# A change to a kernel

A Trainium2 kernel in Tile. Each change is traced through the code before it is run; then its result is given, and at the end why.

## The reference

~~~python
import math
import jax, jax.numpy as jnp
from jax import lax
import numpy as np
D_MODEL = 1024
BATCH = 1
SEQ = 256
DEPTH = 2
N_MIXERS = 2
N_SSD_LAYERS = (DEPTH + 1) // 2
N_SC_LAYERS = DEPTH // 2
RMS_EPS = 1e-5
D_FF = 2816
SSD_EXPAND = 2
SSD_D_INNER = SSD_EXPAND * D_MODEL
SSD_HEAD_DIM = 64
SSD_N_HEADS = SSD_D_INNER // SSD_HEAD_DIM
SSD_N_GROUPS = 4
SSD_HEADS_PER_GROUP = SSD_N_HEADS // SSD_N_GROUPS
SSD_D_STATE = 128
SSD_CONV_W = 4
SSD_CHUNK = 128
SSD_CONV_DIM = SSD_D_INNER + 2 * SSD_N_GROUPS * SSD_D_STATE
SSD_IN_DIM = SSD_D_INNER + SSD_CONV_DIM + SSD_N_HEADS
SSD_DT_MIN = 1e-3
SSD_DT_MAX = 1e-1
SC_CONV_W = 3
kernel_name = "hybrid_ssd_shortconv_macaron"
def rmsnorm(x, w):
    xf = x.astype(jnp.float32)
    inv = lax.rsqrt(jnp.mean(xf * xf, axis=-1, keepdims=True) + RMS_EPS)
    return (xf * inv).astype(x.dtype) * w
def swiglu(h, w_gate, w_up, w_down):
    return (jax.nn.silu(h @ w_gate) * (h @ w_up)) @ w_down
def causal_dwconv(u, w):
    k_w = w.shape[0]
    s = u.shape[1]
    upad = jnp.pad(u, ((0, 0), (k_w - 1, 0), (0, 0)))
    out = upad[:, 0:s] * w[0]
    for k in range(1, k_w):
        out = out + upad[:, k:k + s] * w[k]
    return out
def causal_decay(a_cs):
    t = a_cs.shape[-1]
    seg = a_cs[..., :, None] - a_cs[..., None, :]
    mask = jnp.tril(jnp.ones((t, t), dtype=bool))
    return jnp.exp(jnp.where(mask, seg, -jnp.inf))
def ssd_chunked(x, dt, a, bm, cm):
    b, s = x.shape[0], x.shape[1]
    nc = s // SSD_CHUNK
    G, E, P, L = SSD_N_GROUPS, SSD_HEADS_PER_GROUP, SSD_HEAD_DIM, SSD_CHUNK
    x_dt = x.astype(jnp.float32) * dt[..., None]
    xc = x_dt.reshape(b, nc, L, G, E, P)
    ac = (dt * a).reshape(b, nc, L, G, E).transpose(0, 3, 4, 1, 2)
    bc = bm.astype(jnp.float32).reshape(b, nc, L, G, SSD_D_STATE)
    cc = cm.astype(jnp.float32).reshape(b, nc, L, G, SSD_D_STATE)
    a_cs = jnp.cumsum(ac, axis=-1)
    lmat = causal_decay(a_cs)
    cb = jnp.einsum("bclgn,bcsgn->bgcls", cc, bc)
    y_diag = jnp.einsum("bgcls,bgecls,bcsgep->bclgep", cb, lmat, xc)
    decay_states = jnp.exp(a_cs[..., -1:] - a_cs)
    states = jnp.einsum("bclgn,bgecl,bclgep->bcgepn", bc, decay_states, xc)
    states = jnp.concatenate([jnp.zeros_like(states[:, :1]), states], axis=1)
    chunk_tot = jnp.pad(a_cs[..., -1], ((0, 0), (0, 0), (0, 0), (1, 0)))
    decay_chunk = causal_decay(jnp.cumsum(chunk_tot, axis=-1))
    new_states = jnp.einsum("bgezc,bcgepn->bzgepn", decay_chunk, states)
    prev_states = new_states[:, :-1]
    y_off = jnp.einsum("bclgn,bcgepn,bgecl->bclgep", cc, prev_states, jnp.exp(a_cs))
    return (y_diag + y_off).reshape(b, s, SSD_N_HEADS, P)
def ssd_mixer(h, w_in, conv_w, conv_b, dt_bias, a_log, d_skip, norm_w, w_out):
    b, s, _ = h.shape
    zxbcdt = h @ w_in
    z = zxbcdt[..., :SSD_D_INNER]
    xbc = zxbcdt[..., SSD_D_INNER:SSD_D_INNER + SSD_CONV_DIM]
    dt_raw = zxbcdt[..., SSD_D_INNER + SSD_CONV_DIM:]
    xbc = jax.nn.silu(causal_dwconv(xbc, conv_w) + conv_b)
    gn = SSD_N_GROUPS * SSD_D_STATE
    xs = xbc[..., :SSD_D_INNER].reshape(b, s, SSD_N_HEADS, SSD_HEAD_DIM)
    bm = xbc[..., SSD_D_INNER:SSD_D_INNER + gn].reshape(b, s, SSD_N_GROUPS, SSD_D_STATE)
    cm = xbc[..., SSD_D_INNER + gn:].reshape(b, s, SSD_N_GROUPS, SSD_D_STATE)
    dt = jax.nn.softplus(dt_raw.astype(jnp.float32) + dt_bias.astype(jnp.float32))
    a = -jnp.exp(a_log.astype(jnp.float32))
    y = ssd_chunked(xs, dt, a, bm, cm)
    y = y + xs.astype(jnp.float32) * d_skip.astype(jnp.float32)[:, None]
    y = y.reshape(b, s, SSD_D_INNER)
    g = y * jax.nn.silu(z.astype(jnp.float32))
    gg = g.reshape(b, s, SSD_N_GROUPS, SSD_D_INNER // SSD_N_GROUPS)
    gg = gg * lax.rsqrt(jnp.mean(gg * gg, axis=-1, keepdims=True) + RMS_EPS)
    g = gg.reshape(b, s, SSD_D_INNER).astype(h.dtype) * norm_w
    return g @ w_out
def shortconv_mixer(h, w_in, conv_w, w_out):
    bcu = h @ w_in
    bg = bcu[..., :D_MODEL]
    cg = bcu[..., D_MODEL:2 * D_MODEL]
    u = bcu[..., 2 * D_MODEL:]
    v = causal_dwconv(cg * u, conv_w)
    return (bg * v) @ w_out
def setup_inputs(seed: int = 0) -> dict:
    key = jax.random.key(seed)
    ks = jax.random.split(key, 20)
    f32 = jnp.float32
    nrm = lambda k, shape, fan_in: jax.random.normal(k, shape, f32) * (fan_in ** -0.5)
    x = jax.random.normal(ks[0], (BATCH, SEQ, D_MODEL), f32)
    norm_w = 1.0 + 0.01 * jax.random.normal(ks[1], (DEPTH, 3, D_MODEL), f32)
    ffn_w_gate = nrm(ks[2], (DEPTH, 2, D_MODEL, D_FF), D_MODEL)
    ffn_w_up = nrm(ks[3], (DEPTH, 2, D_MODEL, D_FF), D_MODEL)
    ffn_w_down = nrm(ks[4], (DEPTH, 2, D_FF, D_MODEL), D_FF)
    ssd_w_in = nrm(ks[5], (N_SSD_LAYERS, D_MODEL, SSD_IN_DIM), D_MODEL)
    ssd_conv_w = nrm(ks[6], (N_SSD_LAYERS, SSD_CONV_W, SSD_CONV_DIM), SSD_CONV_W)
    ssd_conv_b = 0.01 * jax.random.normal(ks[7], (N_SSD_LAYERS, SSD_CONV_DIM), f32)
    dt0 = jnp.exp(jax.random.uniform(ks[8], (N_SSD_LAYERS, SSD_N_HEADS), f32)
                  * (math.log(SSD_DT_MAX) - math.log(SSD_DT_MIN)) + math.log(SSD_DT_MIN))
    ssd_dt_bias = dt0 + jnp.log(-jnp.expm1(-dt0))
    ssd_a_log = jnp.log(jax.random.uniform(ks[9], (N_SSD_LAYERS, SSD_N_HEADS), f32, 1.0, 16.0))
    ssd_d = 1.0 + 0.1 * jax.random.normal(ks[10], (N_SSD_LAYERS, SSD_N_HEADS), f32)
    ssd_norm_w = 1.0 + 0.01 * jax.random.normal(ks[11], (N_SSD_LAYERS, SSD_D_INNER), f32)
    ssd_w_out = nrm(ks[12], (N_SSD_LAYERS, SSD_D_INNER, D_MODEL), SSD_D_INNER)
    sc_w_in = nrm(ks[13], (N_SC_LAYERS, D_MODEL, 3 * D_MODEL), D_MODEL)
    sc_conv_w = nrm(ks[14], (N_SC_LAYERS, SC_CONV_W, D_MODEL), SC_CONV_W)
    sc_w_out = nrm(ks[15], (N_SC_LAYERS, D_MODEL, D_MODEL), D_MODEL)
    final_norm_w = 1.0 + 0.01 * jax.random.normal(ks[16], (D_MODEL,), f32)
    return {"x": x, "norm_w": norm_w, "ffn_w_gate": ffn_w_gate, "ffn_w_up": ffn_w_up,
            "ffn_w_down": ffn_w_down, "ssd_w_in": ssd_w_in, "ssd_conv_w": ssd_conv_w,
            "ssd_conv_b": ssd_conv_b, "ssd_dt_bias": ssd_dt_bias, "ssd_a_log": ssd_a_log,
            "ssd_d": ssd_d, "ssd_norm_w": ssd_norm_w, "ssd_w_out": ssd_w_out,
            "sc_w_in": sc_w_in, "sc_conv_w": sc_conv_w, "sc_w_out": sc_w_out,
            "final_norm_w": final_norm_w}
def reference(x, norm_w, ffn_w_gate, ffn_w_up, ffn_w_down, ssd_w_in, ssd_conv_w, ssd_conv_b,
              ssd_dt_bias, ssd_a_log, ssd_d, ssd_norm_w, ssd_w_out, sc_w_in, sc_conv_w,
              sc_w_out, final_norm_w):
    for i in range(DEPTH):
        x = x + 0.5 * swiglu(rmsnorm(x, norm_w[i, 0]), ffn_w_gate[i, 0], ffn_w_up[i, 0], ffn_w_down[i, 0])
        h = rmsnorm(x, norm_w[i, 1])
        j = i // N_MIXERS
        if i % N_MIXERS == 0:
            mix = ssd_mixer(h, ssd_w_in[j], ssd_conv_w[j], ssd_conv_b[j], ssd_dt_bias[j],
                            ssd_a_log[j], ssd_d[j], ssd_norm_w[j], ssd_w_out[j])
        else:
            mix = shortconv_mixer(h, sc_w_in[j], sc_conv_w[j], sc_w_out[j])
        x = x + mix
        x = x + 0.5 * swiglu(rmsnorm(x, norm_w[i, 2]), ffn_w_gate[i, 1], ffn_w_up[i, 1], ffn_w_down[i, 1])
    return rmsnorm(x, final_norm_w)
_drawn_inputs = setup_inputs
def setup_inputs(seed=0):
    import zlib
    import numpy as np
    out = dict(_drawn_inputs(seed))
    spreads = {}
    factors = {'norm_w': 2.96,
     'ssd_conv_b': 4.222,
     'ssd_norm_w': 21.238,
     'final_norm_w': 32.724,
     'ssd_d': 8.0}
    for name, (base, spread) in spreads.items():
        noise = np.random.default_rng([zlib.crc32(name.encode()), seed]).standard_normal(out[name].shape)
        drawn = base * np.exp(spread * noise) if base else spread * noise
        out[name] = __import__('jax').numpy.asarray(drawn.astype(out[name].dtype))
    for name, factor in factors.items():
        out[name] = (out[name] * factor).astype(out[name].dtype)
    return out
~~~

## The kernel

This version passes the check below.

~~~python
from contextlib import ExitStack
import numpy as np
import concourse.bacc as bacc
import concourse.bass as bass
import concourse.tile as tile
from concourse import mybir
from concourse._compat import with_exitstack
from concourse.bass_utils import run_bass_kernel_spmd
F32 = mybir.dt.float32
F32R = mybir.dt.float32r
AF = mybir.ActivationFunctionType
ALU = mybir.AluOpType
P = 128
T = 256
D = 1024
DFF = 2816
KD = D // P
KF = DFF // P
NH = 32
DI = 2048
EPS = 1e-5
UNIT = 8 * P
HALF = D // 2
C_NORM = 0
C_SSDN = C_NORM + 48
C_CW = C_SSDN + 16
C_CB = C_CW + 96
C_SCW = C_CB + 24
C_DSK = C_SCW + 24
C_DTB = C_DSK + 16
C_ALOG = C_DTB + 32
C_ALL = C_ALOG + 32
def tile_order():
    o = []
    def col(a, c, ks, w=P):
        o.extend((a, k * P, c, w) for k in ks)
    def heads(cols, nk, last):
        for a, c in cols:
            col(a, c, range(nk - last))
        for a, c in cols:
            col(a, c, range(nk - last, nk))
    def ffn(i, j, first=False):
        g, u, d = f"gate{i}{j}", f"up{i}{j}", f"down{i}{j}"
        if first:
            for k in range(KD):
                col(g, 0, [k])
                col(u, 0, [k])
        else:
            heads([(g, 0), (u, 0)], KD, 2)
        for m in range(1, KF):
            col(g, m * P, range(KD))
            col(u, m * P, range(KD))
        if (i, j) == (1, 1):
            for n in range(2):
                col(d, n * HALF, range(KF), HALF)
            return
        heads([(d, 0), (d, P)], KF, 2)
        for m in range(2, KD):
            col(d, m * P, range(KF))
    ffn(0, 0, True)
    s = "ssd_in"
    b0, c0 = DI + DI, DI + DI + 512
    heads([(s, b0), (s, c0)], KD, 1)
    col(s, DI + 3072, range(KD), NH)
    for g in range(1, 4):
        col(s, b0 + g * P, range(KD))
        col(s, c0 + g * P, range(KD))
    for step in SSD_STEPS:
        kind, h = step[0], int(step[1])
        if kind in "xz":
            col(s, (DI if kind == "x" else 0) + (2 * h + int(step[2])) * P, range(KD))
        if kind == "o":
            for k, m in out_order(h, int(step[2])):
                col("ssd_out", m * P, [k])
    ffn(0, 1)
    ffn(1, 0)
    s = "sc_in"
    heads([(s, 0), (s, D), (s, 2 * D)], KD, 2)
    for m in range(1, KD):
        for b in range(3):
            col(s, b * D + m * P, range(KD))
    heads([("sc_out", 0), ("sc_out", P)], KD, 2)
    for m in range(2, KD):
        col("sc_out", m * P, range(KD))
    ffn(1, 1)
    return o
SSD_STEPS = (
    "d0 d1 x00 p0 z00 x10 b0 x01 x11 c0 z01 d2 x20 x30 t0 x50 c1 x31 z10 d3 x40 x21 x41 t1 z11 x51 "
    "c2 x60 x61 e0 x70 x71 c3 z20 z21 e1 y0 t2 z30 y1 z31 t3 e2 z40 z41 e3 n0 y2 z50 r0 y3 e4 t4 "
    "o00 z51 t5 e5 o01 o02 o03 n1 y4 t6 z60 r1 e6 z61 y5 t7 z70 e7 y6 z71 o10 o11 n2 o12 y7 o13 r2 "
    "o20 n3 o21 o22 r3 o23 o30 o31 o32 o33"
).split()
SILU_TILES = 6
RELU_HEADS = 2
def out_order(g, q):
    ks = range(4 * g, 4 * g + 4)
    if g < 3:
        return [(ks[q], m) for m in range(KD)]
    return [(k, m) for k in ks for m in (2 * q, 2 * q + 1)]
def units():
    us, cur, w, cap = [], [], 0, 2 * P
    for t in tile_order():
        if w + t[3] > cap:
            us.append(cur)
            cur, w = [], 0
            cap = 2 * P if len(us) < KD else 4 * P if len(us) < KD + 4 else UNIT
        cur.append(t)
        w += t[3]
    us.append(cur)
    return us
class Weights:
    LOOK = 2
    RAW = 5
    AHEAD = 14
    def __init__(self, nc, pool, flat, us):
        self.nc, self.pool, self.flat, self.us = nc, pool, flat, us
        self.raw, self.parts = {}, {}
        self.loaded = self.split_to = self.cur = self.idx = 0
        self.off = 0
    def load(self):
        u = self.loaded
        w = sum(t[3] for t in self.us[u])
        r = self.pool.tile([P, UNIT], F32, tag="raw", name=f"raw{u}", bufs=self.RAW)
        src = self.flat[self.off : self.off + P * w].rearrange("(p c) -> p c", p=P)
        self.nc.sync.dma_start(r[:, :w], src)
        self.off += P * w
        self.raw[u] = (r, w)
        self.loaded += 1
        if self.loaded == self.AHEAD:
            self.then()
    def split(self):
        u = self.split_to
        while self.loaded <= min(u + self.RAW - 1, len(self.us) - 1):
            self.load()
        r, w = self.raw.pop(u)
        hi = self.pool.tile([P, UNIT], F32R, tag="whi", name=f"whi{u}", bufs=self.LOOK + 2)
        lo = self.pool.tile([P, UNIT], F32R, tag="wlo", name=f"wlo{u}", bufs=self.LOOK + 2)
        self.nc.scalar.copy(hi[:, :w], r[:, :w])
        self.nc.vector.tensor_sub(lo[:, :w], r[:, :w], hi[:, :w].bitcast(F32))
        self.parts[u] = (hi, lo)
        self.split_to += 1
    def next(self, a, r0, c0):
        if self.idx == len(self.us[self.cur]):
            self.parts.pop(self.cur)
            self.cur += 1
            self.idx = 0
        while self.split_to <= min(self.cur + self.LOOK, len(self.us) - 1):
            self.split()
        u = self.us[self.cur]
        t = u[self.idx]
        assert t[:3] == (a, r0, c0), (t, a, r0, c0)
        o = sum(x[3] for x in u[: self.idx])
        self.idx += 1
        hi, lo = self.parts[self.cur]
        return hi[:, o : o + t[3]], lo[:, o : o + t[3]]
@with_exitstack
def trunk(ctx: ExitStack, tc: tile.TileContext, xT, flat, par, cst, fin, out):
    nc = tc.nc
    vec, act, pe = nc.vector, nc.scalar, nc.tensor
    const = ctx.enter_context(tc.tile_pool(name="const", bufs=1))
    wp = ctx.enter_context(tc.tile_pool(name="wp", bufs=2))
    big = ctx.enter_context(tc.tile_pool(name="big", bufs=1))
    tmp = ctx.enter_context(tc.tile_pool(name="tmp", bufs=2))
    psum = ctx.enter_context(tc.tile_pool(name="psum", bufs=1, space=bass.MemoryType.PSUM))
    dram = ctx.enter_context(tc.tile_pool(name="dram", bufs=1, space=bass.MemoryType.DRAM))
    W = Weights(nc, wp, flat, units())
    xa = const.tile([P, KD + KD * T], F32, tag="x", name="x")
    x = xa[:, KD:].rearrange("p (k t) -> p k t", k=KD)
    pr = const.tile([P, C_ALL], F32, tag="pr", name="pr")
    cs = const.tile([P, 3, P], F32, tag="cs", name="cs")
    meanD = const.tile([P, P], F32, tag="meanD", name="meanD")
    vec.memset(meanD, 1.0 / D)
    epst = const.tile([P, 1], F32, tag="eps", name="eps")
    vec.memset(epst, EPS)
    cuts = [0] + [KD + k * T for k in (1, 2, 4, 6, 8)]
    for a, b in zip(cuts, cuts[1:]):
        W.load()
        nc.sync.dma_start(xa[:, a:b], xT[:, a:b])
    W.then = lambda: (nc.sync.dma_start(pr, par), nc.sync.dma_start(cs, cst))
    ident, tri, tris = cs[:, 0], cs[:, 1], cs[:, 2]
    ones = const.tile([P, 2], F32, tag="ones", name="ones")
    vec.memset(ones, 1.0)
    mhalf = const.tile([P, 2], F32, tag="mhalf", name="mhalf")
    vec.memset(mhalf, -0.5)
    def c(i):
        return pr[:, i : i + 1]
    n = [0]
    def nm(s):
        n[0] += 1
        return f"{s}_{n[0]}"
    def pair():
        return psum.tile([P, 2, 512], F32, tag="pp", name=nm("pp"), bufs=2)
    def single():
        return psum.tile([P, 512], F32, tag="ps", name=nm("ps"), bufs=4)
    def sb(tag, shape, bufs=2, dt=F32):
        return tmp.tile(shape, dt, tag=tag, name=nm(tag), bufs=bufs)
    def behind(i, first):
        if first is not None:
            tc.add_manual_dep(
                i.ins, first.ins.name,
                mybir.DependencyInfo(mybir.DependencyClass.NoSync, mybir.DependencyReason.DATA),
                reason="order",
            )
        return i
    def mm(ps, a, k, col, xs, first, last):
        hi, lo = W.next(a, k * P, col)
        if last:
            pe.matmul(ps[:, :T], lo, xs[:, 0], start=False, stop=False)
        pe.matmul(ps, hi, xs.rearrange("p a t -> p (a t)"), start=first, stop=last)
        if not last:
            pe.matmul(ps[:, :T], lo, xs[:, 0], start=False, stop=False)
    def mm3(ps, a, k, col, xs, first, last):
        hi, lo = W.next(a, k * P, col)
        pe.matmul(ps, hi, xs[:, 0], start=first, stop=False)
        pe.matmul(ps, hi, xs[:, 1], start=False, stop=False)
        trail.append(pe.matmul(ps, lo, xs[:, 0], start=False, stop=last))
    trail = []
    def run(f, tgts, nk, xs, last=0):
        cuts = ((0, nk - last), (nk - last, nk))
        if last == nk:
            cuts = [(k, k + 1) for k in range(nk)]
        for lo_k, hi_k in cuts:
            for ps, a, col in tgts:
                for k in range(lo_k, hi_k):
                    f(ps, a, k, col, xs[k], k == 0, k == nk - 1)
    def hilo(dst, src):
        act.copy(dst[:, 0], src)
        vec.tensor_sub(dst[:, 1], src, dst[:, 0].bitcast(F32))
    st = {}
    x2 = big.tile([P, KD, T], F32, tag="x2", name="x2", bufs=1)
    def feed(m, widx, sq=True):
        xm = x[:, m]
        w = c(C_NORM + widx * 8 + m) if widx else xa[:, m : m + 1]
        t = big.tile([P, 2, T], F32R, tag="xhl", name=nm("xhl"), bufs=KD)
        act.activation(t[:, 0], xm, AF.Copy, scale=w)
        vec.scalar_tensor_tensor(
            t[:, 1], xm, w, t[:, 0].bitcast(F32), op0=ALU.mult, op1=ALU.subtract
        )
        st.setdefault("xhl", []).append(t)
        if sq:
            squares(m)
    def squares(m, first=None):
        xm = x[:, m]
        if m == 0:
            s = st["sq"] = sb("sqs", [P, T], 2)
            behind(act.activation(s, xm, AF.Square), first)
        else:
            q = sb("sq", [P, T], 2)
            behind(act.activation(q, xm, AF.Square), first)
            vec.tensor_add(st["sq"], st["sq"], q)
    def rms_inv(mean, sq):
        ps = single()
        pe.matmul(ps[:, :T], mean, sq, start=True, stop=True)
        r = sb("rt", [P, T], 1)
        act.activation(r, ps[:, :T], AF.Sqrt, bias=epst)
        v = sb("inv", [P, T], 2)
        vec.reciprocal(v, r)
        return v
    def tok_inv(scale, sq):
        ps = single()
        for b in range(2):
            pe.matmul(
                ps[:, 2 * b : 2 * b + 2], sq[:, b * P : (b + 1) * P], ones, start=True, stop=True
            )
        v = sb("tv", [P, 2], 2)
        act.activation(v, ps[:, 0:4:2], AF.Identity, bias=epst, scale=scale)
        nc.gpsimd.tensor_tensor(v, v, mhalf, op=ALU.pow)
        return v
    def spread(v):
        q = single()
        for b in range(2):
            pe.matmul(
                q[:, b * P : (b + 1) * P], v[:, b : b + 1].broadcast_to([P, P]), ident,
                start=True, stop=True,
            )
        return q[:, :T]
    def residual(m, ps, scale, widx):
        xm = x[:, m]
        t = sb("u4", [P, T], 2)
        vec.scalar_tensor_tensor(t, ps[:, T:], scale, xm, op0=ALU.mult, op1=ALU.add)
        vec.scalar_tensor_tensor(xm, ps[:, :T], scale, t, op0=ALU.mult, op1=ALU.add)
        feed(m, widx)
    def both(a):
        return a.unsqueeze(1).broadcast_to([P, 2, T])
    def split_act(t, sg, a, v):
        behind(act.copy(t[:, 0], sg), a)
        behind(vec.tensor_sub(t[:, 1], sg, t[:, 0].bitcast(F32)), v)
    def ffn(i, j, nxt):
        xs = st.pop("xhl")
        g, u, d = f"gate{i}{j}", f"up{i}{j}", f"down{i}{j}"
        acts = []
        inv = None
        done = None
        for m in range(KF):
            pp = pair()
            last = 0 if m else 2 if "sq" in st else KD
            run(mm, [(pp[:, 0], g, m * P), (pp[:, 1], u, m * P)], KD, xs, last)
            pb = sb("t2a", [P, 2, T], 2)
            s = sb("t2b", [P, 2, T], 3)
            first = act.copy(pb, pp[:, :, T:]), vec.tensor_add(s, pp[:, :, :T], pb)
            if done:
                split_act(*done, *first)
            if m == 0:
                if "sq" not in st:
                    for k in range(KD):
                        squares(k, first[0])
                inv = rms_inv(meanD, st.pop("sq"))
            vec.tensor_mul(s, s, both(inv))
            sg = sb("u3", [P, T], 2)
            silu = act.activation(sg, s[:, 0], AF.Silu)
            vec.tensor_mul(sg, sg, s[:, 1])
            t = big.tile([P, 2, T], F32R, tag="blk", name=nm("ac"), bufs=KF)
            acts.append(t)
            done = t, sg
            if nxt is None and 4 <= m < 4 + KD:
                act.activation(x2[:, m - 4], x[:, m - 4], AF.Copy, scale=2.0)
        split_act(*done, None, None)
        if nxt is None:
            behind(act.activation(sb("rt", [P, T], 1)[:, :1], epst, AF.Sqrt), silu)
            finale(d, acts)
        else:
            project(d, KF, acts, 2, 0.5, nxt)
    def finale(a, acts):
        late = 4
        sums, ys = [], {}
        for n in range(2):
            fw = big.tile([P, 1, HALF], F32, tag="xhl", name=nm("fw"), bufs=KD)
            nc.sync.dma_start(fw, fin[:, n * HALF : (n + 1) * HALF].partition_broadcast(P))
            ps = [single() for _ in range(2)]
            for b in range(2):
                for j in range(4):
                    pe.matmul(
                        ps[b][:, j * P : (j + 1) * P], x2[:, 4 * n + j, b * P : (b + 1) * P], ident,
                        is_transpose=True, start=j == 0, stop=False,
                    )
            def products(b, k, hi, lo):
                xh, xl = (acts[k][:, e, b * P : (b + 1) * P] for e in range(2))
                pe.matmul(ps[b], xh, hi, start=False, stop=False)
                pe.matmul(ps[b], xh, lo, start=False, stop=False)
                pe.matmul(ps[b], xl, hi, start=False, stop=k == KF - 1)
            ws = [None] * KF
            for k in range(KF):
                ws[k] = W.next(a, k * P, n * HALF)
                for b in range(2 if k < KF - late else 0):
                    products(b, k, *ws[k])
            for b in range(2):
                for k in range(KF - late, KF):
                    products(b, k, *ws[k])
                junk = big.tile([P, HALF], F32, tag="xhl", name=nm("junk"), bufs=KD)
                s = sb("ss", [P, 1], 4)
                act.activation(junk, ps[b], AF.Square, accum_out=s)
                y = ys[b, n] = big.tile([P, HALF], F32, tag="xhl", name=nm("y"), bufs=KD)
                vec.scalar_tensor_tensor(
                    y, ps[b], 0.5, fw[:, 0], op0=ALU.mult, op1=ALU.mult
                )
                if n == 0:
                    e = sb("se", [P, 1], 2)
                    vec.tensor_scalar(e, s, 0.25 / D, EPS, op0=ALU.mult, op1=ALU.add)
                    sums.append(e)
                    continue
                inv = sb("tv", [P, 2], 2)[:, :1]
                act.activation(inv, s, AF.Sqrt, bias=sums[b], scale=0.25 / D)
                vec.reciprocal(inv, inv)
                rows = out[b * P : (b + 1) * P]
                vec.tensor_scalar_mul(y, y, inv)
                nc.sync.dma_start(rows[:, HALF:], y)
                act.activation(ys[b, 0], ys[b, 0], AF.Copy, scale=inv)
                nc.scalar.dma_start(rows[:, :HALF], ys[b, 0])
    def project(a, nk, ins, last, scale, nxt, head=2):
        ps = [single() for _ in range(head)]
        run(mm, [(ps[m], a, m * P) for m in range(head)], nk, ins, last)
        for m in range(head):
            residual(m, ps[m], scale, nxt)
        for m in range(head, KD):
            p1 = single()
            run(mm, [(p1, a, m * P)], nk, ins)
            residual(m, p1, scale, nxt)
    def ssd(nxt):
        xs = st.pop("xhl")
        sq = st.pop("sq")
        ea = sb("ea", [P, NH], 1)
        tc.keep_in_program_order(act.activation(ea, pr[:, C_ALOG : C_ALOG + NH], AF.Exp))
        nc.gpsimd.tensor_scalar_mul(ea, ea, -1.0)
        def conv_silu(dst, u, ct):
            a = sb("u2", [P, T], 3)
            def w(k):
                return c(C_CW + ct * 4 + k)
            act.activation(a, u, AF.Identity, bias=c(C_CB + ct), scale=w(3))
            for sh in (1, 2, 3):
                vec.scalar_tensor_tensor(
                    a[:, sh:], u[:, : T - sh], w(3 - sh), a[:, sh:], op0=ALU.mult, op1=ALU.add
                )
            silu(dst, a)
        exps, silus = [], []
        def silu(dst, src):
            silus.append(behind(act.activation(dst, src, AF.Silu), exps[0] if exps else None))
        b0, c0 = 2 * DI, 2 * DI + 512
        bT = [sb(f"bT{g}", [P, T], 1) for g in range(4)]
        cT = [sb(f"cT{g}", [P, T], 1) for g in range(4)]
        cbm = [sb(f"cbm{g}", [P, 3, P], 1) for g in range(4)]
        raw = [None] * 4
        def bc(g):
            pp = pair()
            run(
                mm3,
                [(pp[:, 0, :T], "ssd_in", b0 + g * P), (pp[:, 1, :T], "ssd_in", c0 + g * P)],
                KD, xs, 1 if g == 0 else 0,
            )
            return pp
        def bc_norm(g, pp):
            raw[g] = sb("bc", [P, 2, T], 3)
            vec.tensor_mul(raw[g], pp[:, :, :T], both(inv))
        def bc_conv(g):
            conv_silu(bT[g], raw[g][:, 0], 16 + g)
            conv_silu(cT[g], raw[g][:, 1], 20 + g)
        def renorm(m, first=None):
            f = sb("u1", [P, T], 3)
            behind(vec.tensor_mul(f, x[:, m], inv), first)
            w = c(C_NORM + 8 + m)
            t = big.tile([P, 2, T], F32R, tag="blk", name=nm("xn"), bufs=KF)
            act.activation(t[:, 0], f, AF.Copy, scale=w)
            vec.scalar_tensor_tensor(
                t[:, 1], f, w, t[:, 0].bitcast(F32), op0=ALU.mult, op1=ALU.subtract
            )
            return t
        def dt_path():
            pt = single()
            for b in range(2):
                pe.transpose(pt[:, b * NH : (b + 1) * NH], db[:NH, b * P : (b + 1) * P], ident[:NH, :NH])
            v, e, s, z, q, dt = (sb(f"dt{k}", [P, 2, NH], 1) for k in range(6))
            vec.tensor_add(
                v,
                pt[:, : 2 * NH].rearrange("p (b h) -> p b h", b=2),
                pr[:, C_DTB : C_DTB + NH].unsqueeze(1).broadcast_to([P, 2, NH]),
            )
            vec.scalar_tensor_tensor(e, v, -1.0, v, op0=ALU.mult, op1=ALU.max)
            exps.append(act.activation(e, e, AF.Exp, scale=-1.0))
            vec.tensor_scalar(s, e, 0.5, 1.0, op0=ALU.mult, op1=ALU.add)
            vec.reciprocal(s, s)
            pool = nc.gpsimd
            pool.tensor_mul(s, e, s)
            pool.tensor_mul(z, s, s)
            co = [1.0 / (k * 2.0 ** (k - 1)) for k in range(1, 17, 2)]
            pool.tensor_scalar(q, z, co[7], co[6], op0=ALU.mult, op1=ALU.add)
            for a in co[5::-1]:
                pool.tensor_mul(q, q, z)
                pool.tensor_scalar_add(q, q, a)
            pool.tensor_mul(q, q, s)
            pool.tensor_scalar_max(v, v, 0.0)
            pool.tensor_add(dt, q, v)
            ac = sb("ac", [P, 2, NH], 1)
            pool.tensor_mul(ac, dt, ea.unsqueeze(1).broadcast_to([P, 2, NH]))
            return dt, ac
        def decay_path(dt, ac, first):
            pa = single()
            behind(
                pe.matmul(
                    pa[:, : 2 * NH], tri, ac.rearrange("p b h -> p (b h)"), start=True, stop=True
                ),
                first,
            )
            pe.matmul(pa[:, 2 * NH : 3 * NH], tris, ac[:, 0], start=True, stop=True)
            pc = single()
            for b in range(2):
                pe.matmul(pc[:NH, b * P : (b + 1) * P], ac[:, b], tri, start=True, stop=True)
            at = sb("at", [P, T], 1)
            act.copy(at[:NH], pc[:NH, :T])
            ad = dram.tile([NH, T], F32, tag="ad", name="ad")
            nc.scalar.dma_start(ad, at[:NH])
            acs = sb("acs", [P, 3, NH], 1)
            vec.tensor_copy(acs, pa[:, : 3 * NH].rearrange("p (b h) -> p b h", b=3))
            return acs, ad
        def cb_path(g):
            pcb = single()
            pe.matmul(pcb[:, :T], bT[g][:, :P], cT[g], start=True, stop=True)
            pe.matmul(pcb[:, T : T + P], bT[g][:, P:], cT[g][:, P:], start=True, stop=True)
            vec.tensor_mul(
                cbm[g][:, 0:3:2],
                pcb[:, : 3 * P].rearrange("p (b t) -> p b t", b=3)[:, 0:3:2],
                tri.unsqueeze(1).broadcast_to([P, 2, P]),
            )
            act.copy(cbm[g][:, 1], pcb[:, P:T])
        pp = bc(0)
        inv = sb("inv", [P, T], 2)
        tinv = tok_inv(1.0 / D, sq)
        pdt = single()
        run(mm, [(pdt[:NH], "ssd_in", DI + 3072)], KD, xs)
        act.copy(inv, spread(tinv))
        db = sb("db", [P, T], 1)
        act.copy(db[:NH], pdt[:NH, T:])
        vec.tensor_add(db[:NH], pdt[:NH, :T], db[:NH])
        vec.tensor_mul(db[:NH], db[:NH], inv[:NH])
        bc_norm(0, pp)
        pp = bc(1)
        xn = [renorm(m) for m in range(4)]
        bc_norm(1, pp)
        with tc.high_priority(offset=400):
            dt, ac = dt_path()
        pp = bc(2)
        xn += [renorm(m) for m in range(4, 8)]
        bc_norm(2, pp)
        pp = bc(3)
        bc_norm(3, pp)
        xh, zh, gp = {}, {}, {}
        xdt, mt, acb = {}, {}, {}
        outs = [None] * 16
        decays = []
        def do_p(_):
            with tc.high_priority(offset=100):
                decays.extend(decay_path(dt, ac, trail[-1]))
        def do_b(_):
            bcast(0)
            bcast(1)
        def bcast(h):
            a = acb[h] = sb("acb", [P, 4, T], 2)
            nc.scalar.dma_start(a, decays[1][4 * h : 4 * h + 4].partition_broadcast(P))
        def do_x(h, e):
            if e == 0:
                xh[h] = big.tile([P, 2, T], F32, tag="blk", name=nm("xs"), bufs=KF)
            ps = single()
            run(mm3, [(ps[:, :T], "ssd_in", DI + (2 * h + e) * P)], KD, xn)
            conv_silu(xh[h][:, e], ps[:, :T], 2 * h + e)
        def do_z(h, e):
            if e == 0:
                zh[h] = big.tile([P, 2, T], F32, tag="blk", name=nm("zs"), bufs=KF)
            ps = single()
            run(mm3, [(ps[:, :T], "ssd_in", (2 * h + e) * P)], KD, xn)
            z = zh[h][:, e]
            if 2 * h + e < SILU_TILES:
                silu(z, ps[:, :T])
            else:
                th = sb("u3", [P, T], 2)
                act.activation(th, ps[:, :T], AF.Tanh, scale=0.5)
                vec.scalar_tensor_tensor(z, th, 1.0, ps[:, :T], op0=ALU.add, op1=ALU.mult)
        def do_t(h):
            pt = single()
            for ch in range(2):
                for e in range(2):
                    pe.transpose(
                        pt[:, ch * T + e * P : ch * T + (e + 1) * P],
                        xh[h][:, e, ch * P : (ch + 1) * P],
                        ident,
                    )
            ptv = pt.rearrange("p (c h q) -> p c h q", c=2, h=4)
            hs = slice(4 * h, 4 * h + 4)
            a = xdt[h] = sb("t2a", [P, 2, 4, 64], 2)
            vec.tensor_mul(a, ptv, dt[:, :, hs].unsqueeze(3).broadcast_to([P, 2, 4, 64]))
        def do_e(h):
            g = h // 2
            a, acs = acb[h], decays[0]
            e = mt[h] = sb("mt", [P, 4, 3, P], 2)
            for q in range(4):
                hd = 4 * h + q
                for ch in range(2):
                    aq, eq, bias = a[:, q, ch * P : (ch + 1) * P], e[:, q, 2 * ch], acs[:, ch, hd : hd + 1]
                    if q < RELU_HEADS:
                        act.activation(eq, aq, AF.Relu, bias=bias, scale=-1.0)
                    else:
                        vec.tensor_scalar(eq, aq, bias, 0.0, op0=ALU.subtract, op1=ALU.min)
            r = RELU_HEADS
            behind(act.activation(e[:, :r, 0:3:2], e[:, :r, 0:3:2], AF.Exp, scale=-1.0), silus[-1])
            behind(act.activation(e[:, r:, 0:3:2], e[:, r:, 0:3:2], AF.Exp), silus[-1])
            for q in range(4):
                hd = 4 * h + q
                behind(
                    act.activation(e[:, q, 1], a[:, q, P:], AF.Exp, bias=acs[:, 2, hd : hd + 1]),
                    silus[-1],
                )
            vec.tensor_mul(e, e, cbm[g].unsqueeze(1).broadcast_to([P, 4, 3, P]))
            if h + 2 < 8:
                bcast(h + 2)
        def do_y(h):
            g = h // 2
            py = single()
            for e in range(2):
                for first in (True, False):
                    for b in range(2):
                        hd = 2 * e + b
                        o = py[64 * b : 64 * b + 64, e * T : (e + 1) * T]
                        if first:
                            pe.matmul(
                                o, xdt[h][:, 0, hd], mt[h][:, hd, :2].rearrange("p c t -> p (c t)"),
                                start=True, stop=False,
                            )
                        else:
                            pe.matmul(
                                o[:, P:], xdt[h][:, 1, hd], mt[h][:, hd, 2], start=False, stop=True
                            )
            for e in range(2):
                m = 2 * h + e
                y = sb("u4", [P, T], 2)
                vec.scalar_tensor_tensor(
                    y, xh[h][:, e], c(C_DSK + m), py[:, e * T : (e + 1) * T], op0=ALU.mult, op1=ALU.add
                )
                z = zh[h][:, e]
                if m < SILU_TILES:
                    vec.tensor_mul(z, y, z)
                else:
                    vec.scalar_tensor_tensor(z, y, 0.5, z, op0=ALU.mult, op1=ALU.mult)
                if m % 4 == 0:
                    gp[g] = sb("gsq", [P, T], 2)
                    act.activation(gp[g], z, AF.Square)
                else:
                    q = sb("sq", [P, T], 2)
                    act.activation(q, z, AF.Square)
                    nc.gpsimd.tensor_add(gp[g], gp[g], q)
        def group_norm(g):
            iv = spread(ginv[g])
            for m in range(4 * g, 4 * g + 4):
                z = zh[m // 2][:, m % 2]
                f = sb("u4", [P, T], 2)
                vec.scalar_tensor_tensor(f, z, c(C_SSDN + m), iv, op0=ALU.mult, op1=ALU.mult)
                if g < 2:
                    t = big.tile([P, 2, T], F32R, tag="xhl", name=nm("gn"), bufs=KD)
                else:
                    t = big.tile([P, 2, T], F32R, tag="blk", name=nm("gn"), bufs=KF)
                outs[m] = t
                hilo(t, f)
        ginv = {}
        def do_n(g):
            ginv[g] = tok_inv(1.0 / 512, gp[g])
        acc = []
        def do_o(g, q):
            if not acc:
                acc.extend([pair(), pair()])
            for k, m in out_order(g, q):
                hi, lo = W.next("ssd_out", k * P, m * P)
                o = acc[m // 4][:, m % 4 // 2, m % 2 * T : (m % 2 + 1) * T]
                xk = outs[k]
                pe.matmul(o, hi, xk[:, 0], start=k == 0 and m % 2 == 0, stop=False)
                pe.matmul(o, hi, xk[:, 1], start=False, stop=False)
                pe.matmul(o, lo, xk[:, 0], start=False, stop=k == 15 and m % 2 == 1)
                if k == 15 and m % 2 == 1:
                    for mm_ in (m - 1, m):
                        xm = x[:, mm_]
                        o = acc[m // 4][:, m % 4 // 2, mm_ % 2 * T : (mm_ % 2 + 1) * T]
                        vec.tensor_add(xm, o, xm)
                        feed(mm_, nxt)
        todo = {
            "x": do_x, "z": do_z, "t": do_t, "e": do_e, "p": do_p, "b": do_b, "y": do_y, "n": do_n, "r": group_norm,
            "c": cb_path, "d": bc_conv, "o": do_o,
        }
        for step in SSD_STEPS:
            todo[step[0]](*map(int, step[1:]))
    def shortconv(nxt):
        xs = st.pop("xhl")
        sq = st.pop("sq")
        outs = []
        inv = inv2 = None
        for m in range(KD):
            ps = [single() for _ in range(3)]
            run(mm3, [(ps[b][:, :T], "sc_in", b * D + m * P) for b in range(3)], KD, xs, 2 if m == 0 else 0)
            if m == 0:
                inv = rms_inv(meanD, sq)
                inv2 = sb("inv2", [P, T], 1)
                vec.tensor_mul(inv2, inv, inv)
            q = sb("u1", [P, T], 3)
            act.copy(q, ps[1][:, :T])
            vec.tensor_mul(q, ps[2][:, :T], q)
            vec.tensor_mul(q, q, inv2)
            v = sb("u2", [P, T], 3)
            def w(k):
                return c(C_SCW + m * 3 + k)
            act.activation(v, q, AF.Copy, scale=w(2))
            for sh in (1, 2):
                vec.scalar_tensor_tensor(
                    v[:, sh:], q[:, : T - sh], w(2 - sh), v[:, sh:], op0=ALU.mult, op1=ALU.add
                )
            vec.tensor_mul(v, ps[0][:, :T], v)
            vec.tensor_mul(v, v, inv)
            t = big.tile([P, 2, T], F32R, tag="blk", name=nm("sv"), bufs=KF)
            hilo(t, v)
            outs.append(t)
        project("sc_out", KD, outs, 2, 1.0, nxt)
    act.activation(sb("tv", [P, 2], 2)[:, :1], epst, AF.Silu)
    ps = single()
    for _ in range(8):
        pe.matmul(ps[:, :P], meanD, meanD, start=True, stop=True)
    for m in range(KD):
        if m < 4:
            W.split()
        feed(m, 0, sq=False)
    ffn(0, 0, 1)
    ssd(2)
    ffn(0, 1, 3)
    ffn(1, 0, 4)
    shortconv(5)
    ffn(1, 1, None)
def per_channel(a):
    a = np.asarray(a, np.float32)
    t = a.shape[-1] // P
    return a.reshape(-1, t, P).transpose(2, 0, 1)
def kernel(**inputs):
    z = {k: np.asarray(v) for k, v in inputs.items()}
    src = {"ssd_in": z["ssd_w_in"][0], "ssd_out": z["ssd_w_out"][0],
           "sc_in": z["sc_w_in"][0], "sc_out": z["sc_w_out"][0]}
    for i in range(2):
        for j in range(2):
            src[f"gate{i}{j}"] = z["ffn_w_gate"][i, j]
            src[f"up{i}{j}"] = z["ffn_w_up"][i, j]
            src[f"down{i}{j}"] = z["ffn_w_down"][i, j]
    us = units()
    flat = np.empty(sum(P * t[3] for u in us for t in u), np.float32)
    o = 0
    for u in us:
        w = sum(t[3] for t in u)
        blk = flat[o : o + P * w].reshape(P, w)
        cc = 0
        for a, r0, c0, wd in u:
            blk[:, cc : cc + wd] = src[a][r0 : r0 + P, c0 : c0 + wd]
            cc += wd
        o += P * w
    xT = z["x"][0].reshape(T, KD, P).transpose(2, 1, 0).reshape(P, KD * T)
    xT = np.concatenate([per_channel(z["norm_w"][0, 0]).reshape(P, KD), xT], axis=1)
    par = np.concatenate(
        [
            per_channel(z["norm_w"]).reshape(P, 48),
            per_channel(z["ssd_norm_w"]).reshape(P, 16),
            per_channel(z["ssd_conv_w"]).transpose(0, 2, 1).reshape(P, 96),
            per_channel(z["ssd_conv_b"]).reshape(P, 24),
            per_channel(z["sc_conv_w"]).transpose(0, 2, 1).reshape(P, 24),
            per_channel(np.repeat(z["ssd_d"][0], 64)).reshape(P, 16),
            np.broadcast_to(z["ssd_dt_bias"], (P, NH)),
            np.broadcast_to(z["ssd_a_log"], (P, NH)),
        ],
        axis=1,
    )
    par = np.ascontiguousarray(par)
    i = np.arange(P)
    cst = np.stack(
        [i[:, None] == i[None], i[:, None] <= i[None], i[:, None] > i[None]], axis=1
    ).astype(np.float32)
    fin = np.asarray(z["final_norm_w"], np.float32).reshape(1, D)
    arrays = {"xT": xT, "flat": flat, "par": par, "cst": cst, "fin": fin}
    nc = bacc.Bacc("TRN2", target_bir_lowering=False, num_devices=1)
    args = [
        nc.dram_tensor(k, a.shape, mybir.dt.from_np(a.dtype), kind="ExternalInput").ap()
        for k, a in arrays.items()
    ]
    out = nc.dram_tensor("out", (T, D), F32, kind="ExternalOutput").ap()
    with tile.TileContext(nc) as tc:
        trunk(tc, *args, out)
    r = run_bass_kernel_spmd(nc, [arrays], core_ids=[0])
    return np.asarray(r.results[0]["out"]).reshape(1, T, D)
~~~

## The check

Each version is built for the chip and then run in the instruction-level simulator with its race detector on. The run must end, and the outputs must be finite and agree with the reference within bounds. A version can fail by a data race, a semaphore race, a deadlock, NaN or inf, wrong values, a read of memory that it has not written, or a refusal by the build. The simulator fills memory that was never written with NaN and refuses most reads of bytes that still belong to an earlier tile. Tile gives a tile its slot at its first write; tiles of one tag take their slots in the order in which the code first writes them, while other ready work may be reordered; a deadlock over slots is found when the kernel is built.

## Change 1, to the kernel above

~~~diff
--- before.py
+++ after.py
@@ -92,6 +92,7 @@
 ).split()
 SILU_TILES = 6
 RELU_HEADS = 2
+BEHIND = 6
 def out_order(g, q):
     ks = range(4 * g, 4 * g + 4)
     if g < 3:
@@ -387,11 +388,12 @@
                 return c(C_CW + ct * 4 + k)
             act.activation(a, u, AF.Identity, bias=c(C_CB + ct), scale=w(3))
             for sh in (1, 2, 3):
-                vec.scalar_tensor_tensor(
+                i = vec.scalar_tensor_tensor(
                     a[:, sh:], u[:, : T - sh], w(3 - sh), a[:, sh:], op0=ALU.mult, op1=ALU.add
                 )
             silu(dst, a)
-        exps, silus = [], []
+            convs[ct] = i, silus[-1]
+        exps, silus, convs = [], [], {}
         def silu(dst, src):
             silus.append(behind(act.activation(dst, src, AF.Silu), exps[0] if exps else None))
         b0, c0 = 2 * DI, 2 * DI + 512
@@ -549,14 +551,17 @@
             g = h // 2
             a, acs = acb[h], decays[0]
             e = mt[h] = sb("mt", [P, 4, 3, P], 2)
+            vfirst, afirst = convs[BEHIND] if h < 2 else (None, None)
             for q in range(4):
                 hd = 4 * h + q
                 for ch in range(2):
                     aq, eq, bias = a[:, q, ch * P : (ch + 1) * P], e[:, q, 2 * ch], acs[:, ch, hd : hd + 1]
                     if q < RELU_HEADS:
-                        act.activation(eq, aq, AF.Relu, bias=bias, scale=-1.0)
+                        behind(act.activation(eq, aq, AF.Relu, bias=bias, scale=-1.0), afirst)
                     else:
-                        vec.tensor_scalar(eq, aq, bias, 0.0, op0=ALU.subtract, op1=ALU.min)
+                        behind(
+                            vec.tensor_scalar(eq, aq, bias, 0.0, op0=ALU.subtract, op1=ALU.min), vfirst
+                        )
             r = RELU_HEADS
             behind(act.activation(e[:, :r, 0:3:2], e[:, :r, 0:3:2], AF.Exp, scale=-1.0), silus[-1])
             behind(act.activation(e[:, r:, 0:3:2], e[:, r:, 0:3:2], AF.Exp), silus[-1])
~~~

### Trace

1. Hunks, in order.
 - Constant `BEHIND = 6`; a plain Python integer, no buffer.
 - `conv_silu`: the result of each shifted `vec.scalar_tensor_tensor` is kept in `i`, and after `silu(dst, a)` the line `convs[ct] = i, silus[-1]` records two instructions. No operand, tag or shape moves.
 - `exps, silus, convs = [], [], {}`: a new dict in the scope of `ssd`.
 - `do_e`: `vfirst, afirst = convs[BEHIND] if h < 2 else (None, None)`; the `Relu` activations and `vec.tensor_scalar` calls are wrapped in `behind` with these. Tags touched by the wrapped instructions: `mt` (2 slots, written), `acb` (2 slots, read), `acs` (read). No PSUM bank is newly touched.

2. Is `convs` bound before it is used? `conv_silu` is defined above the line that makes `convs`, but it is a closure and runs only from `bc_conv` and `do_x`, both called from the `SSD_STEPS` loop at the end of `ssd`. By then the dict exists. `silus` has the same standing, and `silu(dst, a)` appends before `silus[-1]` is taken, so the recorded activation is the Silu of that very convolution.

3. Which keys are written, and is key 6 there in time? `bc_conv(g)` passes 16+g and 20+g: keys 16 to 23. `do_x(h, e)` passes `2 * h + e`: keys 0 to 15. Key 6 is therefore h=3, e=0, step `x30`. The step string begins `d0 d1 x00 p0 z00 x10 b0 x01 x11 c0 z01 d2 x20 x30 t0 x50 ...` and reaches `e0` only after `c2 x60 x61`; `e1` comes after `z21`. So `x30` has been traced before both reads, with no `KeyError`. For e2 to e7 the conditional gives `(None, None)` without touching the dict.

4. What does `i` hold at the record? The loop runs sh = 1, 2, 3; after it `i` is the sh=3 instruction, the last vector write of the convolution tile. No outer `i` of `ssd` is shadowed; the `i` parameter belongs to `ffn`. In `behind`, the line `if first is not None` lets the None pair through and returns the instruction unchanged. Otherwise it uses `i.ins` and `first.ins.name`. The passing code already passes activation, `tensor_sub`, `tensor_mul` and matmul results through `behind`; here `tensor_scalar` results are used as `i` and a `scalar_tensor_tensor` result as `first`. Whether those two builders return the same kind of object is not printed, though nothing in the lines treats them as a different kind of builder.

5. Does the edge link instructions of one engine? The class is `NoSync`, which adds no semaphore, so it could only be trusted inside one queue. The first member of the pair is a `vec` instruction and goes to `vec.tensor_scalar` calls; the second is the `act` Silu and goes to `act.activation(... AF.Relu ...)`. Unpacking order `vfirst, afirst` matches `i, silus[-1]`. ScalarE and VectorE queues are strict FIFO according to the Trainium skill's TensorE page, so each edge is an issue-order statement on one queue.

6. Does any data now rely on that unsynchronised edge? For e0, q=0 and ch=0: the Relu reads `acb[0]` and `acs`, writes `mt[0]` at `e[:, 0, 0]`. The Silu of x30 reads a `u2` tile and writes a `blk` tile. No byte in common. For q=2: `tensor_scalar` reads `acb[0]`, writes `e[:, 2, 0]`; the sh=3 operation reads `ps` and `u2` and writes `u2`. Again disjoint. Real dependencies (the `acb` DMA, the `acs` copy, the later Exp and `tensor_mul`) are still tracked from accesses, since no access line was removed. The same holds for h=1 with `acb[1]` and the second `mt` slot.

7. Could the new order close a cycle? All edges run from a later-traced instruction to an earlier one. Count for one block: q=0,1 give 4 Relu edges, q=2,3 give 4 vector edges; two blocks give 16 edges, all on x30. What x30 itself needs: weights, `xn`, a `ps` slot, a `u2` slot, the `blk` slot of `xh[3]`, and `exps[0]` through `silu`. `exps[0]` comes from `dt_path`, traced before the step loop and given high priority. None of these needs `mt`, an e step or a y step.

8. Slots deserve their own test: can a slot x30 needs be held until e0 finishes? `u2` has 3 slots, freed when the Silu of each convolution reads it; each such tile is earlier in code order. `ps` tiles of earlier steps are released by convolutions, the Silu of the z steps, transposes' readers, `cb_path` and `decay_path`, again not e0. `blk` has 22 slots; before `x30` are 8 `xn` tiles plus `xs` for h=0,1,2 and `zs` for h=0, with h=3 making 13. The `ffn` activations that held `blk` end with their project. First write of the `xh[3]` tile therefore needs nothing from do_e.

9. The other direction: the Relu and min parts, which write `mt` and read `acb`, may now start later. `bcast(2)`, called at the end of `do_e(0)`, reuses the slot of `acb[0]` and its DMA is issued from ScalarE. Could that DMA sit in the ScalarE queue ahead of an activation x30 needs? It cannot be placed before the readers of `acb[0]`, including the vector ones, which now follow x30's sh=3 operation, which follows x30's Identity activation. All of x30's needed ScalarE work precedes it. e2's `mt` slot waits for `y0`, traced before `e2`, as previously.

10. Does the change even push past existing order? The Exp activations in e0 already go behind `silus[-1]`, which is x61's Silu, later than x30's. The added constraint only stops the Relu and min parts from starting sooner than x30. Relu writes and the Exp with scale −1.0 are numerically unchanged, as are the operand scales and biases; table choice on ScalarE is not affected in value, since the skill says relu is filler in every set.

11. Weighing: no buffer, shape, semaphore or value changes; every new edge is same-engine and points backward in code order. The riskiest new piece is the lookup `convs[BEHIND]` together with its ordering edges, closed by `x30` standing before `e0` in `SSD_STEPS` and by the None test in `behind`. The small remaining doubt is a scheduler cycle over slots, for which steps 7 to 9 find no path. The forecast is that the version will pass.

Verdict before the run: it passes the check (chance of passing: 95 in 100).

### Result

The version passed the check. It also gave the right result on a Trainium2 chip.

## Why change 1 passed

A near version produced NaN or inf:

~~~text
NonfiniteError: dt.float32@acb_231_2543_set:[[1024, 128], [1, 128]]_acted has 489 nonfinite elements, 2.984619140625%
~~~

From that version to this one (the hunks that bear on the fault; 2 others are left out):

~~~diff
--- before.py
+++ after.py
@@ -468,7 +471,5 @@
             nc.scalar.dma_start(ad, at[:NH])
             acs = sb("acs", [P, 3, NH], 1)
-            pav = pa[:, : 3 * NH].rearrange("p (b h) -> p b h", b=3)
-            vec.tensor_scalar_mul(acs[:, :2], pav[:, :2], -1.0)
-            vec.tensor_copy(acs[:, 2], pav[:, 2])
+            vec.tensor_copy(acs, pa[:, : 3 * NH].rearrange("p (b h) -> p b h", b=3))
             return acs, ad
         def cb_path(g):
@@ -551,17 +552,25 @@
             a, acs = acb[h], decays[0]
             e = mt[h] = sb("mt", [P, 4, 3, P], 2)
+            vfirst, afirst = convs[BEHIND] if h < 2 else (None, None)
             for q in range(4):
                 hd = 4 * h + q
-                for blk, ch, bias in ((0, 0, 0), (1, 1, 2), (2, 1, 1)):
-                    behind(
-                        act.activation(
-                            e[:, q, blk], a[:, q, ch * P : (ch + 1) * P], AF.Exp,
-                            bias=acs[:, bias, hd : hd + 1],
-                        ),
-                        silus[-1],
-                    )
-            vec.scalar_tensor_tensor(
-                e, e, 1.0, cbm[g].unsqueeze(1).broadcast_to([P, 4, 3, P]), op0=ALU.min, op1=ALU.mult
-            )
+                for ch in range(2):
+                    aq, eq, bias = a[:, q, ch * P : (ch + 1) * P], e[:, q, 2 * ch], acs[:, ch, hd : hd + 1]
+                    if q < RELU_HEADS:
+                        behind(act.activation(eq, aq, AF.Relu, bias=bias, scale=-1.0), afirst)
+                    else:
+                        behind(
+                            vec.tensor_scalar(eq, aq, bias, 0.0, op0=ALU.subtract, op1=ALU.min), vfirst
+                        )
+            r = RELU_HEADS
+            behind(act.activation(e[:, :r, 0:3:2], e[:, :r, 0:3:2], AF.Exp, scale=-1.0), silus[-1])
+            behind(act.activation(e[:, r:, 0:3:2], e[:, r:, 0:3:2], AF.Exp), silus[-1])
+            for q in range(4):
+                hd = 4 * h + q
+                behind(
+                    act.activation(e[:, q, 1], a[:, q, P:], AF.Exp, bias=acs[:, 2, hd : hd + 1]),
+                    silus[-1],
+                )
+            vec.tensor_mul(e, e, cbm[g].unsqueeze(1).broadcast_to([P, 4, 3, P]))
             if h + 2 < 8:
                 bcast(h + 2)
~~~

The change adds only ordering edges: for `h < 2`, each `Relu` in `do_e` goes behind a Silu on the scalar queue, and each `vec.tensor_scalar` there behind a vector instruction. Both come from `convs[6]`, written at `x30`, which `SSD_STEPS` places before `e0` and `e1`. The edges point to earlier-traced work that needs no `mt` tile.

The values could most easily break in the lines being wrapped. For a source position later than the target, the decay exponent is positive. `AF.Relu` with `scale=-1.0`, followed by `Exp` with `scale=-1.0`, keeps it at or below 0; `op0=ALU.subtract, op1=ALU.min` against 0.0 does the same for the other heads. Both survive inside `behind`, operands unchanged.

The near version applies `AF.Exp` to `a` plus the negated `acs`, and clamps afterwards with `op0=ALU.min` at 1.0. The message gives row step 1024, which is 4 × 256 elements of `acb`, and a 128 by 128 read; 489 of 16384 is 2.984619140625%. That fits a diagonal block, likely block 0 or 2 of one head; the message names no head. The rule, from the message, is that a nonfinite activation result stops the run, even if later clamped and masked. By the code's arithmetic the late clamp would give 1.0 and the mask 0, so a chip would likely be unharmed: not run.

The trace in hindsight. The forecast was right. Steps 3 and 7 decided it: `x30` is traced before `e0`, and the 16 edges (8 per block, two blocks) all point to its two instructions. Step 8's count recomputes: 8 `xn`, 3 `xs` and 1 `zs` make 12, and `xh[3]` makes 13 of 22. Step 10 covered the values by saying they are unchanged, without tracing that the exponent is clamped before `Exp`. Step 4 left open whether the vector builders return objects usable in `behind`; the pass settles that, and the doubt in step 11 about a slot cycle for this build.

To carry over. When a change re-wraps or reorders masked decay code, check that the exponent is still clamped before `Exp`, since this checker stops at a nonfinite intermediate, and that each ordering edge points to earlier-traced work on the same engine.
